# A change to a kernel

A Trainium2 kernel in Tile. Each change is traced through the code before it is run; then its result is given, and at the end why.

## The inputs

From the reference program:

~~~python
D_MODEL = 1024
BATCH = 1
SEQ = 1024
DEPTH = 2
HEAD_DIM = 64
A_HEADS = D_MODEL // (4 * HEAD_DIM)
IDX_HEADS = 4
IDX_DIM = 64
DSA_TOPK = 256
B_HEADS = D_MODEL // (2 * HEAD_DIM)
B_WIDTH = B_HEADS * HEAD_DIM
DECAY_LORA = 64
AAA_LORA = 64
GATE_LORA = 128
GN_EPS = 64e-5
C_HEADS = D_MODEL // (4 * HEAD_DIM)
CMP_LEN = 32
CMP_STRIDE = 16
CMP_HID = 256
SEL_LEN = 64
SEL_TOPN = 16
WIN = 512
Q_BLOCK = 128
ROPE_THETA = 10000.0
NORM_EPS = 1e-6
NEG = -1e30
MIX_WIDTH = A_HEADS * HEAD_DIM + B_WIDTH + C_HEADS * HEAD_DIM
A_COLS = (A_HEADS * HEAD_DIM, HEAD_DIM, HEAD_DIM, IDX_HEADS * IDX_DIM, IDX_DIM, IDX_HEADS)
B_COLS = (B_WIDTH, B_WIDTH, B_WIDTH, DECAY_LORA, AAA_LORA, GATE_LORA)
C_COLS = (C_HEADS * HEAD_DIM, 6 * HEAD_DIM, 3 * C_HEADS)
IN_COLS = sum(A_COLS) + sum(B_COLS) + sum(C_COLS)
FFN_HIDDEN = ((8 * D_MODEL // 3 + 255) // 256) * 256
kernel_name = 'hymba_dsa_rwkv7_nsa_block'
_first_inputs = setup_inputs
_narrow_inputs = setup_inputs
~~~

The reference program's inputs, by name, type and shape:

~~~text
x: float32 [1, 1024, 1024]
c: float32 [1, 1024]
ada_w: float32 [2, 1024, 6144]
ada_b: float32 [2, 6144]
norm1_g: float32 [2, 1024]
w_in: float32 [2, 1024, 3152]
dsa_q_g: float32 [2, 64]
dsa_k_g: float32 [2, 64]
rwkv_mu: float32 [2, 1792]
rwkv_w0: float32 [2, 512]
rwkv_w2: float32 [2, 64, 512]
rwkv_a0: float32 [2, 512]
rwkv_a2: float32 [2, 64, 512]
rwkv_g2: float32 [2, 128, 512]
rwkv_k_k: float32 [2, 512]
rwkv_k_a: float32 [2, 512]
rwkv_r_k: float32 [2, 8, 64]
rwkv_ln_w: float32 [2, 512]
rwkv_ln_b: float32 [2, 512]
nsa_q_g: float32 [2, 64]
nsa_k_g: float32 [2, 64]
nsa_pe: float32 [2, 2, 32, 64]
nsa_w1: float32 [2, 2, 2048, 256]
nsa_w2: float32 [2, 2, 256, 64]
w_out: float32 [2, 1024, 1024]
norm2_g: float32 [2, 1024]
ffn_wi: float32 [2, 1024, 5632]
ffn_wo: float32 [2, 2816, 1024]
~~~

## The kernel

This version passes the check below. Parts that the changes do not touch are left out, as marked.

~~~python
# ... lines 1 to 4 stand in the diff
import concourse.bacc as bacc
import concourse.bass as bass
import concourse.tile as tile
from concourse import mybir
from concourse._compat import with_exitstack
F32 = mybir.dt.float32
F32R = mybir.dt.float32r
BF16 = mybir.dt.bfloat16
I32 = mybir.dt.int32
I8 = mybir.dt.int8
# ... lines 15 to 17 left out
PSUM = bass.MemoryType.PSUM
DRAM = bass.MemoryType.DRAM
L = 2
T = 1024
D = 1024
HF = 512
NB = 8
# ... lines 25 to 58 left out
NV = _o
# ... lines 60 to 100 left out
def rope_tables():
    half = np.arange(32, dtype=np.float32) / np.float32(32)
    inv = np.power(np.float32(10000.0), -half).astype(np.float32)
# ... lines 104 to 106 left out
def lay_out(inp):
    f = lambda n: np.asarray(inp[n])
    A = {}
# ... lines 110 to 112 left out
    vec = np.zeros((L, 128, NV), np.float32)
# ... lines 114 to 155 left out
class Held:
    def __init__(self, weave, tag, key, make):
        self.weave, self.tag, self.key, self.make = weave, tag, key, make
        self.touches, self.end, self.got = 0, 0.0, None
# ... lines 160 to 171 left out
class Stream:
    def __init__(self, prio, time, turn, gen, scope):
        self.prio, self.time, self.turn, self.gen = prio, time, turn, gen
        self.enter(scope)
    def enter(self, scope):
        self.scope, self.step, self.tiles, self.children = scope, 0, 0, 0
class Weave:
    def __init__(self, bufs, plan=None):
        self.bufs, self.plan = bufs, plan
        self.free, self.ready, self.live = {}, {}, []
        self.held, self.used, self.gaps = {}, {}, {}
        self.spare = {tag: [(0.0, i) for i in range(n)] for tag, n in bufs.items()}
        self.cur = Stream(0, 0.0, 0, None, "first")
        self.events, self.due, self.tiles = {}, {}, []
    def now(self):
        return self.free.get("PE", 0.0)
    def tile(self, tag, make):
        c = self.cur
        h = Held(self, tag, (c.scope, c.tiles), make)
        c.tiles += 1
        return h
# ... lines 193 to 210 left out
    def done(self, h, t):
        h.end = max(h.end, t)
# ... lines 213 to 216 left out
    def place(self, eng, t, cost):
        gaps, end = self.gaps.setdefault(eng, []), self.free.get(eng, 0.0)
# ... lines 219 to 227 left out
        self.free[eng] = s + cost
        return s + cost
    def issue(self, eng, cost, args, outs):
        hs = []
        for a in list(args) + list(outs):
            h = self.held.get(a.tensor.name)
            if h and h not in hs:
                hs.append(h)
        for h in hs:
            self.touch(h)
        t = max([self.ready.get(a.tensor.name, 0.0) for a in args] + [h.since for h in hs] + [0.0])
        if eng == "PE":
            t = self.free[eng] = max(t, self.now()) + cost
        elif eng == "D":
            t += cost
        else:
            t = self.place(eng, t, cost)
        for a in outs:
            self.ready[a.tensor.name] = t + LAT.get(eng, 0.0)
        for h in hs:
            self.done(h, t)
    def lifetimes(self):
# ... lines 250 to 255 left out
        for scope, ev in self.events.items():
            peak = {}
            at = ev[-1][0]
# ... lines 259 to 270 left out
    def fits(self, s):
        need = self.plan.need.get((s.scope, s.step), {})
        free = {tag: n - self.used.get(tag, 0) for tag, n in self.bufs.items()}
# ... lines 274 to 301 left out
        return max(self.ready.get(a.tensor.name, 0.0) for a in w)
    def add(self, prio, gen, scope=None):
        c = self.cur
        c.children += 1
        self.live.append(Stream(prio, self.now(), len(self.live) + 1e-3, gen, scope or (c.scope, "child", c.children)))
    def enter(self, *scope):
        self.cur.enter(scope)
    def run(self, *streams):
# ... lines 310 to 312 left out
        while self.live:
            now = self.now()
            ready = sorted((s for s in self.live if s.time <= now + 1e-9), key=lambda s: (s.prio, s.turn))
            s = next((s for s in ready if not self.plan or self.fits(s)), None)
            if idle > 1000 and ready:
                s = ready[0]
            if s is None:
                later = [s.time for s in self.live if s.time > now + 1e-9]
                if later:
                    self.free["PE"] = min(later)
                    continue
                idle = 2000
                continue
            self.cur = s
            try:
                w = next(s.gen)
            except StopIteration:
                self.live.remove(s)
                continue
            n += 1
            s.time, s.turn = self.when(w), n
            idle += 1
            if not isinstance(w, (int, float)):
                s.step += 1
# ... lines 337 to 373 stand in the diff
        SG.update({n: "d" for n in ("lora", "rwraw", "rwa", "xr", "nsq", "nt", "nex", "kex", "qss", "hl", "hh", "x", "rot", "rt", "cos", "sin", "z", "iq", "q", "T1", "T2",
                                    "dsq", "kd", "o_in", "olo", "ohi", "lead", "sg", "actlo", "acthi", "gdhi", "gdlo", "rghi", "rglo")})
    AHEAD, RAWA = 2, 2
# ... lines 377 to 383 stand in the diff
        cnt[0] += 1
        return f"{s}_{cnt[0]}"
# ... lines 386 to 420 stand in the diff
    def b8(ap):
        return ap[:, None, :].to_broadcast([128, 8, 64])
    def v8(t):
# ... lines 424 to 427 left out
    halves = (up, dn)
    def mm(o, l, r, start=True, stop=True, **kw):
        o, l, r = flat(o), flat(l), flat(r)
# ... lines 431 to 449 stand in the diff
    class Feed:
        def __init__(self, items):
            self.items, self.raw, self.split = list(items), [], []
        def load(self, n):
            while len(self.raw) < n and self.items:
                src, w, *led = self.items.pop(0)
                raw = slot("wraw")
                dst = raw[:, :w]
                if len(src.shape) == 3:
                    dst = dst.rearrange("p (k n) -> p k n", k=src.shape[1])
                SY.dma_start(dst, src)
                self.raw.append((raw, w, bool(led)))
        def ahead(self, n=AHEAD):
            self.load(1)
            while len(self.split) < n and self.raw:
                raw, w, led = self.raw.pop(0)
                self.split.append(split(raw, w, "w", G))
# ... lines 467 to 473 left out
    def split(t, w, name, eng):
        hi, lo = slot(name + "hi", F32R), slot(name + "lo", F32R)
        S.activation(hi[:, :w], t[:, :w], AF.Copy)
        eng.tensor_tensor(lo[:, :w], t[:, :w], hi.bitcast(F32)[:, :w], op=ALU.subtract)
# ... lines 478 to 489 left out
        V.tensor_scalar(i, x.bitcast(I32), 1, None, op0=ALU.logical_shift_right)
        V.tensor_scalar(y.bitcast(I32), i, -1.0, float(0x5F3759DF), op0=ALU.mult, op1=ALU.add)
        for _ in range(3):
# ... lines 493 to 497 left out
        ps = pst(name)
# ... lines 499 to 503 left out
        ps = pst(name)
# ... lines 505 to 509 left out
        ps = pst(name)
# ... lines 511 to 513 left out
    flags = set()
    def until(*names):
        while not flags.issuperset(names):
            yield 0.5
    def urgent(gen):
        key = nm("urgent")
        box = []
        def run():
            box.append((yield from gen))
            flags.add(key)
        def get():
            yield from until(key)
# ... lines 526 to 538 stand in the diff
        first = l == 0
        gk = [(g, k) for k in range(8) for g in range(4)] if first else [(g, k) for g in range(4) for k in range(8)]
        loads = []
        def load():
            if gk:
                g, k = gk.pop(0)
                t = slot("ada" if l or rnd else "ada0")
                SY.dma_start(t, A["ada"][l, k, 4 * rnd + g])
                loads.append((g, k, t))
        for _ in range(ahead):
            load()
        if first:
            ps = pst("mod")
            while loads:
                yield [x[2] for x in loads[:4]]
                for g, k, t in loads[:4]:
                    mm(ps[32 * g:32 * g + 1], sc_[:, k:k + 1], t, start=k == 0, stop=k == 7, skip_group_check=True)
# ... lines 556 to 559 left out
        else:
            acc = []
            while loads:
                g, k, t = loads.pop(0)
                yield t
                if k == 0:
                    acc.append(slot("macc"))
                    V.tensor_scalar(acc[g], t, sc_[:, k:k + 1], None, op0=ALU.mult)
                else:
                    V.scalar_tensor_tensor(acc[g], t, sc_[:, k:k + 1], acc[g], op0=ALU.mult, op1=ALU.add)
                load()
            yield acc[3]
            ps = pst("mod")
            for g in range(4):
                mm(ps[32 * g:32 * g + 1], K["one"], acc[g], skip_group_check=True)
        for g in range(4):
            S.copy(rows[32 * g:32 * g + 1], ps[32 * g:32 * g + 1])
        yield rows
        ps = turn(rows, "modT")
        v = lambda t: t.rearrange("p (g j) -> p j g", g=4)
        c0 = rnd * 16
# ... lines 581 to 587 stand in the diff
    qsp = {(l, h): {n: dram(f"q{l}{h}{n}", (128, 4, HF)) for n in "CI"} for l, h in LH}
    osp = {(l, h): [dram(f"o{l}{h}{k}") for k in range(KT)] for l, h in LH}
    class Squares:
        def __init__(self):
            self.acc = None
        def add(self, x):
            sq = slot("nsq")
            S.activation(sq, x, AF.Square)
            if self.acc is None:
                self.acc = sq
            else:
                V.tensor_tensor(self.acc, self.acc, sq, op=ALU.add)
    def gains(l, gname, sc):
        a = small(8, "ncol")
        V.scalar_tensor_tensor(a, mod[l][:, sc:sc + 8], 1.0, vec[l][:, VEC[gname]:VEC[gname] + 8], op0=ALU.add,
                               op1=ALU.mult)
        return a
    def norm(xt, sqs, a, b):
        acc = sqs.acc
        yield acc
        r = rsqrt(sums(acc, one, "ss"), 128, 1.0 / D, 1e-6, name="nex")
# ... lines 609 to 632 left out
    class Lead:
        def __init__(self, key, a, b):
            n = LEAD.get(key, 0)
            self.tag = "hh" if key[0] == "D" else "raw"
            self.n, self.a, self.b, self.act, self.left, self.seen = n, a, b, [], [], 0
            feed.lead = self
        def add(self, x):
            if not self.n:
                return
            k = len(self.act)
            a = self.a[:, k:k + 1]
            hh, hl = slot(self.tag, F32R), slot(self.tag, F32R)
            S.activation(hh, x, AF.Copy, scale=a)
            V.scalar_tensor_tensor(hl, x, a, hh.bitcast(F32), op0=ALU.mult, op1=ALU.subtract)
            self.act.append((hh, hl))
# ... lines 648 to 659 left out
        def end(self, get):
            if not self.n:
                return (yield from get())[0]
            row = slot("wb")
# ... lines 664 to 676 left out
        ps = pst("mm")
# ... lines 678 to 689 left out
    def x_rows(h, i):
        r = [slot("xr") for _ in range(4)]
        for j in range(4):
            t0 = (4 * h + j) * 128
            SY.dma_start(r[j], A["x"][t0:t0 + 128, i * 512:(i + 1) * 512])
        return r
    rows0 = [x_rows(0, 0), x_rows(0, 1)]
    const("sel")
    SY.dma_start(vecs, A["vec"][:, :layers])
    def load_x(h):
        xt = [slot("x") for _ in range(KT)]
        sqs = Squares()
        rows = [x_rows(1, 0)] if h else rows0
        for k in range(KT):
            if k == 4 and h:
                rows.append(x_rows(1, 1))
            r = rows[k // 4]
# ... lines 707 to 715 left out
        return xt, sqs
    class Layer:
        pass
    LY = []
# ... lines 720 to 732 stand in the diff
        V.tensor_scalar(y.ha0, v("a0", 4), 0.5, None, op0=ALU.mult)
        V.tensor_scalar(y.hka, v("ka", 4), 0.5, None, op0=ALU.mult)
        V.tensor_scalar(y.oka, y.hka, -1.0, 1.0, op0=ALU.mult, op1=ALU.add)
        LY.append(y)
    def low_rank(l, h, x):
        y = LY[l]
        for i, rw in enumerate(halves):
            raw, t = slot("rwraw"), slot("rwa", F32R)
            for q in halves:
                SY.dma_start(raw[q], A["rwa"][l, rw])
# ... lines 743 to 747 left out
            for p in range(4):
# ... lines 749 to 755 left out
                zsp[l, h][n] = dram(f"z{l}{h}{n}")
                SY.dma_start(zsp[l, h][n], u)
# ... lines 758 to 778 left out
    def rope_into(dst, src, cs, sn, rows=slice(0, 128)):
# ... lines 780 to 783 left out
        V.tensor_tensor(t[rows], src[rows], cs[rows], op=ALU.mult)
        G.tensor_tensor(r[rows], r[rows], sn[rows], op=ALU.mult)
        V.tensor_tensor(dst[rows], t[rows], r[rows], op=ALU.add)
# ... lines 787 to 803 left out
    def proj(l, h, spills, get, lead=None):
# ... lines 805 to 824 left out
        def c_keys(nme, g):
            def consume(ps):
# ... lines 827 to 831 left out
                def post():
# ... lines 833 to 835 left out
                    rows = up if nme == "T2" else slice(0, 128)
# ... lines 837 to 948 left out
        for i, n in enumerate(names):
            if lead and i == lead.n:
                act = yield from lead.end(get)
            elif i == 0 and not lead:
                act, _ = yield from get()
# ... lines 954 to 970 left out
    def load_q(l, kind, b):
        h, j = divmod(b, 4)
        rows = up if kind == "C" else dn
# ... lines 974 to 979 left out
    def index(l, h):
        y = LY[l]
        yield from until(("tm", l, h), ("idx", l, h), *[("iq", l, h, i) for i in range(4)])
        blocks = [b for b in range(4 * h, 4 * h + 4) if b >= 2]
# ... lines 984 to 1020 left out
    def topk(l, h, blocks):
# ... lines 1022 to 1025 left out
        cn, sg, tg, tg2, tau, need = (tk("cn", 2 * nb), tk("sg"), tk("tg"), tk("tg2"), tk("tau"), tk("need"))
# ... lines 1027 to 1036 left out
        def count(segs, th, src):
# ... lines 1038 to 1049 left out
        V.tensor_tensor(tg, sg, tgt(0), op=ALU.mult)
        V.tensor_tensor(tg, tg, tgt(6), op=ALU.add)
# ... lines 1052 to 1067 left out
        for bit in range(30, -1, -1):
            V.tensor_scalar(tr, cur, 1 << bit, None, op0=ALU.bitwise_or)
            if bit:
                if fine:
                    V.tensor_scalar(nt, tr, -(1 << 31), None, op0=ALU.bitwise_or)
                for i, ci, c, t, n in fine:
                    S.activation(junka[:, :n], t, AF.Sign, bias=nt.bitcast(F32)[:, i:i + 1],
                                 accum_out=cn[:, c:c + 1])
# ... lines 1076 to 1091 left out
        V.tensor_tensor(cur.bitcast(F32), cur.bitcast(F32), nt.bitcast(F32), op=ALU.mult)
        V.tensor_tensor(tau, cur.bitcast(F32), sg, op=ALU.mult)
        for i, ci, c, t, n in seg:
            V.tensor_scalar(t, t, sg[:, i:i + 1], None, op0=ALU.mult)
            V.tensor_scalar(upper(i, ci, t, n), t, tau[:, i:i + 1], 0.0, op0=ALU.is_gt, op1=ALU.add,
                            accum_out=cn[:, c:c + 1])
# ... lines 1098 to 1113 left out
    def compress(l, h):
# ... lines 1115 to 1118 left out
        for j in range(2):
# ... lines 1120 to 1155 left out
            for hh in range(2):
# ... lines 1157 to 1164 left out
                gh.append(o)
            yield gh + [w2]
            if j == 0:
                cs, sn = small(32, "ccos", F32, 1)[:, :n], small(32, "csin", F32, 1)[:, :n]
                t0 = 31 + 16 * 31 * h
                for t, m in ((cs, "cos"), (sn, "sin")):
                    SY.dma_start(t[up], A[m][up, t0:t0 + 16 * (n - 1) + 1:16])
# ... lines 1172 to 1178 left out
                G.memset(ones[up, :128], 1.0)
# ... lines 1180 to 1182 left out
                r = rsqrt(ps2[:, :n], n, 1.0 / 64, 1e-6)
                for q in range(2):
                    V.tensor_copy(kr[q * 32:(q + 1) * 32], kg[(q ^ 1) * 32:((q ^ 1) + 1) * 32])
                V.tensor_tensor(kg[up], kg[up], cs[up], op=ALU.mult)
# ... lines 1187 to 1193 stand in the diff
                if h:
                    S.activation(kt[:, 32:63], y.kcmp[0].bitcast(F32)[:, :31], AF.Copy)
                z = 63 if h else 31
                S.activation(kt[:, z:z + 1], ident[:, 0:1], AF.Copy, scale=0.0)
            else:
# ... lines 1199 to 1205 stand in the diff
            yield
        flags.add(("cmp", l, h))
    def pv(po, st, v, pt, last):
        for i in range(2):
            mm(po[i * 64:(i + 1) * 64, :256], v, pt[:, i * 256:(i + 1) * 256], start=not st, stop=last,
               skip_group_check=True)
        st.append(0)
    def attend(l, b, kind, q12, vcol, blocks, bias, s0, gate, po, st, final):
        y = LY[l]
        runs = []
        for kb in blocks:
            if runs and kb // 4 == runs[-1][0] // 4:
                runs[-1].append(kb)
            else:
                runs.append([kb])
# ... lines 1221 to 1223 left out
        for hh in range(4):
            scl = y.rst[:, b, s0 + hh:s0 + hh + 1]
            m2 = small(2, "m2")
            pss = []
            for i, run in enumerate(runs):
                n = len(run) * 128
                ps = pst("at")
                c0 = (run[0] % 4) * 128
                d0 = 128 if n == 128 and c0 == 384 else 0
# ... lines 1233 to 1237 left out
                if mask is not None:
                    p = slot("p")
                    V.tensor_tensor_reduce(p[:, :n], ps[:, d0:d0 + n], mask, 1.0, -BIG, op0=ALU.add, op1=ALU.max,
                                           accum_out=m2[:, i:i + 1])
# ... lines 1242 to 1249 left out
            row = []
# ... lines 1251 to 1292 left out
    def nsa(l, b, q12):
# ... lines 1294 to 1300 left out
        ps = pst("cm")
# ... lines 1302 to 1308 left out
        V.tensor_reduce(mc, pv4, axis=AX.X, op=ALU.max)
# ... lines 1310 to 1330 left out
        for br in range(2):
            kind, vcol = (("nsl", 64), ("nwn", 128))[br]
            blocks = range(b + 1) if br == 0 else range(max(0, b - 4), b + 1)
# ... lines 1334 to 1354 left out
    def att_needs(kind, l, b):
        qs = [("q", l, b // 4), ("tm", l, b // 4)]
        if kind == "C":
            return qs + [(n, l, b // 4) for n in ("nsl", "nwn", "cmp")]
        return qs + [("dsa", l, b // 4)] + ([("topk", l, b // 4)] if b >= 2 else [])
    def att_worker(tasks):
        q12 = {}
        while tasks:
            kind, l, b = t = tasks.pop(0)
            wv.enter("att", l, kind, b)
            yield 0.0
            yield from until(*att_needs(*t))
            if t not in q12:
                q12[t] = load_q(l, kind, b)
            if tasks and tasks[0][1] == l and tasks[0][2] // 4 == b // 4:
                q12[tasks[0]] = load_q(tasks[0][1], tasks[0][0], tasks[0][2])
            yield from (nsa if kind == "C" else dsa)(l, b, q12.pop(t))
            flags.add(("att", kind, l, b))
# ... lines 1373 to 1379 stand in the diff
    cc = lambda hh, j: slice(hh * 256 + j * 64, hh * 256 + j * 64 + 64)
    ct_ = lambda hh, j: slice(j * 128 + hh * 64, j * 128 + hh * 64 + 64)
# ... lines 1382 to 1388 stand in the diff
    def blocks16(t):
        return bass.AP(tensor=t.tensor, offset=t.offset, ap=[[1040, 64], [64, 16], [1, 16]])
    def invert16(d, inv, key):
        d = flat(d)
        tm, o = slot("dg512"), slot("dg64")
        view = lambda t, at, *ap: bass.AP(tensor=t.tensor, offset=t.offset + at, ap=[[t.ap[0][0], 64], *map(list, ap)])
# ... lines 1395 to 1397 left out
        at, pair = 68, view(o, 0, [2, 4], [1, 2])
        for a, b, x in ((2, 35, 3), (18, 1, 2)):
            s = 16 if x == 3 else 1
            V.tensor_tensor(pair, view(d, a, [at, 4], [s, 2]), view(d, b, [at, 4], [0, 2]), op=ALU.mult)
            V.tensor_tensor(view(d, x, [at, 4], [s, 2]), view(d, x, [at, 4], [s, 2]), pair, op=ALU.add)
        yield d
        for n in (4, 8):
# ... lines 1405 to 1408 left out
            for dst, x in ((mid, d), (m12, o)):
                for i in range(g):
                    at, p = 34 * n * i, view(tm, n ** 3 * i, [n * n, n], [n, n], [1, n])
                    if x is d:
                        V.tensor_tensor(p, view(d, at + n, [16, n], [0, n], [1, n]),
                                        view(d, at + 17 * n, [0, n], [1, n], [16, n]), op=ALU.mult)
                    else:
                        V.tensor_tensor(p, view(d, at, [16, n], [0, n], [1, n]),
# ... lines 1417 to 1422 left out
    def rw_unit(l, p, hf):
        y = LY[l]
        key, low, inv = ("inv", l, p, hf), lows[len(units) % NBUF], invs[len(units) % NBUF]
# ... lines 1426 to 1437 left out
        V.tensor_tensor_scan(g, K["rst"], lw, 0.0, op0=ALU.mult, op1=ALU.add)
        gi = slot("gi")
        S.activation(gi, g, AF.Exp, scale=-1.0)
        S.activation(g, g, AF.Exp)
        sq = slot("sq")
        S.activation(sq, k, AF.Square, scale=vc(l, "kk", p))
        yield sq
        rn = rsqrt(sums(sq), 128, None, None, clampmin=1e-24, name="ex")
        f, kt = slot("f"), slot("k2")
        V.tensor_scalar(f, bt, y.hka[:, p:p + 1], y.oka[:, p:p + 1], op0=ALU.mult, op1=ALU.add)
        V.tensor_tensor(kt, k, f, op=ALU.mult)
# ... lines 1449 to 1457 left out
        kw = [n4(bk[i])[:, :, 64 - 64 * i:128 - 64 * i] for i in range(2)]
        ps = cast(rn)
# ... lines 1460 to 1504 left out
        ps = pst("bc")
# ... lines 1506 to 1520 left out
        ps = pst("av")
# ... lines 1522 to 1560 left out
        G.tensor_tensor(v8(dg), b8(K["id64"]), gcb, op=ALU.mult)
# ... lines 1562 to 1578 left out
                    mm(ps[halves[hh], 256 + j * 64:256 + j * 64 + 64], bkt[i][:, ct_(hh, j)], UV[i][:, ct_(hh, j)])
            V.tensor_tensor(par4(MT, i), f4(ps[:, :256]), par4(dg, i), op=ALU.add)
            S.copy(par4(NN, i), f4(ps[:, 256:]))
        yield MT, NN
# ... lines 1583 to 1589 stand in the diff
                if hf == 1:
                    break
                dst = nsb
                y.S[p] = nsb
# ... lines 1594 to 1600 left out
        for i in range(2):
            G.memset(sd[i], 0.0)
# ... lines 1603 to 1611 left out
        py = pst("Y")
# ... lines 1613 to 1625 left out
        V.tensor_reduce(sm_, y8, axis=AX.X, op=ALU.add)
# ... lines 1627 to 1639 left out
        S.activation(o, turn(yy), AF.Identity, scale=vc(l, "lnw", p), bias=vc(l, "lnb", p))
        G.tensor_tensor(o, o, f, op=ALU.add)
        yield gd
        G.tensor_tensor(o, o, gd, op=ALU.mult)
# ... lines 1644 to 1676 left out
    def ffn(l, h):
# ... lines 1678 to 1702 left out
        get = urgent(norm(xt, sqs, lead.a, lead.b))
        act, left = None, lead.n
        for grp in groups:
# ... lines 1706 to 1725 left out
            for fo in range(KT):
# ... lines 1727 to 1732 left out
                if grp is groups[-1] and l + 1 == layers and fo == KT // 2 - 1:
                    wv.add(PR["main"] - 0.5, store(h, xt, 0))
        if l + 1 < layers:
            return spills(l + 1, h, xt), urgent(norm(xt, sqs, lead.a, lead.b)), lead
        wv.add(PR["main"], store(h, xt, 1))
        return None
    def store(h, xt, kh):
        for j in range(4):
# ... lines 1741 to 1750 left out
            SY.dma_start(out[t0:t0 + 128, kh * 512:(kh + 1) * 512], r)
    seq = [("D", 0, 0), ("D", 0, 1)]
    for l in range(layers):
        for h in range(2):
            seq.append(("F", l, h))
            if l + 1 < layers:
                seq.append(("D", l + 1, h))
    feed = Feed([i for k, l, h in seq for i in (items_D(l, h) if k == "D" else items_F(l, h))])
    PR = dict(**{} or dict(index=1, topk=0, cmp=2, att=2, rw=3, rw2=4, lora=2, mod=7, main=8))
# ... lines 1760 to 1766 stand in the diff
            S.activation(blocks[:, x], K["blkw"][:, x.start // 4:x.start // 4 + 1].to_broadcast([128, 64]), AF.Copy)
        for dt, *names in ((BF16, "mask"), (BF16, "msi", "cmpv"), (BF16, "cmpb"), (BF16, "rst"), (I8, "lev", "levT")):
            conv(dt, *names)
            yield
        z = slot("zero")
        G.memset(z, 0.0)
        for t in invs:
            for n, at in ((128, 0), (2, 128 * HF)):
                SY.dma_start(bass.AP(tensor=t.tensor, offset=t.offset + at, ap=[[HF, n], [1, HF]]), z[:n])
    def start(h):
# ... lines 1777 to 1779 left out
        yield from until(("mod", 0, 0))
        act = yield from urgent(norm(xt, sqs, gains(0, "n1", 8), mod[0][:, 0:8]))()
        def get():
            yield from ()
            return act
        X[0, h] = spills(0, h, xt), get
        flags.add(("pre", h))
    def main():
        for kind, l, h in seq:
            wv.enter(kind, l, h)
            yield 0.0
            if kind == "D":
# ... lines 1792 to 1796 left out
    def mods():
        yield from until(("v0",0,0))
        for l in range(layers):
# ... lines 1800 to 1804 left out
    aq = [t for l in range(layers) for h in range(2) for t in
          [("C", l, b) for b in range(4 * h, 4 * h + 4)] + [("A", l, b) for b in range(4 * h, 4 * h + 4)]]
    rq = [(l, p, h) for l in range(layers) for h in range(2) for p in range(4)]
    wv.run((PR["main"], start(0)), (PR["mod"], consts_()), (PR["main"], start(1)), (PR["main"], main()), (PR["mod"], mod_round(0, 0, 16)), *[(PR["att"], att_worker(aq)) for _ in range(NA)],
           (PR["rw"], rw_worker(rq)), (PR["rw2"], rw_worker(rq, lambda t: (t[0], t[2]) in ((0,0),(1,0),(1,1)))),
           (PR["mod"], mods()))
    return None if plan else wv.lifetimes()
# ... lines 1812 to 1827 stand in the diff
    import concourse.tile as _tile
    from concourse import mybir as _mybir
    from concourse.bass_utils import run_bass_kernel_spmd as _run
    arr = lay_out(inputs)
    nc = _bacc.Bacc("TRN2", target_bir_lowering=False, num_devices=1)
    arrays, A = {}, {}
    for n in _NAMES:
        arrays[f"in_{n}_dram"] = arr[n]
        A[n] = nc.dram_tensor(f"in_{n}_dram", arr[n].shape, _mybir.dt.from_np(arr[n].dtype), kind="ExternalInput").ap()
    out = nc.dram_tensor("out_0_dram", (T, D), F32, kind="ExternalOutput").ap()
    with _tile.TileContext(nc, schedule_with_timeline_sim=True) as tc:
        block_kernel(tc, A, out)
    r = _run(nc, [arrays], core_ids=[0])
    return r.results[0]["out_0_dram"].reshape(1, T, D)
~~~

## The check

Each version is built for the chip and then run in the instruction-level simulator with its race detector on. The run must end, and the outputs must be finite and agree with the reference within bounds. A version can fail by a data race, a semaphore race, a deadlock, NaN or inf, wrong values, a read of memory that it has not written, or a refusal by the build. The simulator fills memory that was never written with NaN and refuses most reads of bytes that still belong to an earlier tile. Tile gives a tile its slot at its first write; tiles of one tag take their slots in the order in which the code first writes them, while other ready work may be reordered; a deadlock over slots is found when the kernel is built. The race detector takes semaphore waits and drains, with what follows from them, as order. Queue order serves between TensorE's matmuls and transposes, except in the row-tile case below; on another engine it does not order a compute instruction's write after an earlier compute instruction's read, whatever the distance. It also counts as data races, when nothing orders them, two engines on one PSUM bank and 32-partition quadrant, reads included; two matmuls from different row tiles of one tiling mode into one bank and quadrant; and two Pool instructions in which different Q7 cores both read or both write the same 16 partitions, the cores being counted from each operand's start partition. A wait on an engine's compute instruction covers its earlier compute instructions. Most reads of SBUF or PSUM bytes last written under another tensor's name are refused, padding included.

## Change 1, to the kernel above

~~~diff
--- before.py
+++ after.py
@@ -1,4 +1,5 @@
 import bisect
+import heapq
 import math
 from contextlib import ExitStack
 import numpy as np
@@ -337,37 +338,242 @@
                 idle = 0
 class Plan:
     pass
-LAT = {"PE": 0.1, "V": 0.12, "S": 0.2, "G": 0.15, "D": 2.0}
+LAT = {"PE": 0.17, "V": 0.1, "S": 0.1, "G": 0.1, "D": 0.0}
+def cost_of(key, name, aps, kw):
+    n = max(x.free_size() if callable(x.free_size) else x.free_size for x in aps[:2])
+    psum = any(x.space == PSUM for x in aps[:3])
+    acc = "accum_out" in kw
+    if key == "V":
+        if psum:
+            return 0.1 + n / 860.0 + (0.1 if acc else 0.0)
+        if name == "tensor_scalar":
+            return 0.2 + n / 1250.0 + (0.2 if acc else 0.0)
+        if name == "tensor_tensor_scan":
+            return 1.25
+        return 0.22 + n / 820.0
+    if key == "S":
+        return 0.18 + n / 1180.0 + (0.19 if acc else 0.0)
+    if key == "G":
+        return 0.12 + n / 417.0 if name == "tensor_tensor" else 0.1 + n / 1000.0
+    a, b = aps[:2]
+    plain = all(len(x.ap) <= 2 and x.ap[0][1] == 128 for x in (a, b))
+    return 0.34 if plain else 0.59
 class Timed:
-    def __init__(self, eng, key, weave):
-        self.eng, self.key, self.weave = eng, key, weave
+    def __init__(self, eng, key, weave, program):
+        self.eng, self.key, self.weave, self.program = eng, key, weave, program
     def __getattr__(self, name):
         f = getattr(self.eng, name)
         def call(*a, **k):
             a, k = [flat(x) for x in a], {n: flat(x) for n, x in k.items()}
             aps = [x for x in a + list(k.values()) if isinstance(x, bass.AP)]
             outs = [aps[0]] + ([k["accum_out"]] if "accum_out" in k else [])
+            c = cost_of(self.key, name, aps, k)
             n = max(x.free_size() if callable(x.free_size) else x.free_size for x in aps[:2])
-            slow = any(x.space == PSUM for x in aps[:2]) or name not in ("tensor_copy", "tensor_scalar")
-            if self.key == "V":
-                c = 0.07 + n / (960.0 if slow else 1920.0) + (0.25 if "accum_out" in k else 0.0)
-            elif self.key == "S":
-                c = 0.1 + n / 1200.0 + (0.1 if "accum_out" in k else 0.0)
-            elif self.key == "G":
-                c = 0.05 + n / (420.0 if name == "tensor_tensor" else 270.0)
+            self.weave.issue(self.key, 2.0 + n / 390.0 if self.key == "D" else c, aps, outs)
+            if self.program is not None:
+                self.program.add(self.key, name, a, k, aps, outs, c)
             else:
-                c = n / 390.0
-            self.weave.issue(self.key, c, aps, outs)
-            return f(*a, **k)
+                f(*a, **k)
         return call
+class Born:
+    def __init__(self, pool, shape, dt, name, tag, place):
+        self.pool, self.shape, self.dt, self.name, self.tag, self.place = pool, shape, dt, name, tag, place
+        self.recs, self.before, self.constant = [], None, False
+class Rec:
+    __slots__ = ("key", "name", "a", "k", "cost", "deps", "n", "users", "pe", "func")
+def spread(offset, dims, unit):
+    m = (1 << unit) - 1
+    for step, count in dims:
+        have = 1
+        while step and have < count:
+            more = min(have, count - have)
+            m |= m << (more * step * unit)
+            have += more
+    return m << (offset * unit)
+class Program:
+    def __init__(self):
+        self.recs, self.born, self.places, self.masks = [], {}, {}, {}
+        self.touched = {}
+    def bear(self, ap, pool, shape, dt, name, tag, place):
+        b = self.born[ap.tensor.name] = Born(pool, shape, dt, name, tag, place)
+        b.before = self.places.get(place)
+        self.places[place] = b
+    def region(self, ap, born):
+        key = (ap.offset, ap.ap, str(ap.dtype), born.pool == "dram", tuple(ap.tensor.shape))
+        got = self.masks.get(key)
+        if got is None:
+            if born.pool == "dram":
+                got = (1, spread(ap.offset, ap.ap, 1))
+            else:
+                row = 1
+                for x in ap.tensor.shape[1:]:
+                    row *= x
+                unit = {BF16: 2, I8: 1}.get(ap.dtype, 4)
+                p, c = divmod(ap.offset, row)
+                step, count = ap.ap[0]
+                parts = spread(p, [(step // row, count)], 1)
+                got = (parts, spread(c, ap.ap[1:], unit))
+            self.masks[key] = got
+        return got
+    def add(self, key, name, a, k, aps, outs, cost, pe=None):
+        r = Rec()
+        r.key, r.name, r.a, r.k, r.cost, r.pe = key, name, a, k, cost, pe
+        r.n, r.deps, r.users = len(self.recs), set(), []
+        r.func = a[2] if key == "S" and name == "activation" else None
+        wrote = {id(x) for x in outs}
+        for ap in aps:
+            born = self.born.get(ap.tensor.name)
+            if born is None:
+                continue
+            writes = id(ap) in wrote or (ap is aps[0])
+            own = self.touched.setdefault(ap.tensor.name, ([], []))
+            if born.pool == "ps":
+                hit = False
+                for e, w, eng in own[0]:
+                    if w or writes:
+                        r.deps.add(e)
+                        hit = True
+                if writes:
+                    own[0].clear()
+                if not hit and born.before is not None:
+                    r.deps.update(born.before.recs)
+                own[0].append((r.n, writes, key))
+            else:
+                p, m = self.region(ap, born)
+                hit = False
+                for side in ((0, 1) if writes else (0,)):
+                    keep = []
+                    for e in own[side]:
+                        if e[1] & p and e[2] & m and e[0] != r.n:
+                            r.deps.add(e[0])
+                            hit = True
+                            if writes and not e[1] & ~p and not e[2] & ~m:
+                                continue
+                        keep.append(e)
+                    own[side][:] = keep
+                if not hit and born.before is not None:
+                    r.deps.update(born.before.recs)
+                if writes:
+                    assert not born.constant
+                    own[0].append((r.n, p, m))
+                elif born.pool != "const" or len(born.recs) < 400:
+                    own[1].append((r.n, p, m))
+                else:
+                    born.constant = True
+            born.recs.append(r.n)
+        r.deps.discard(r.n)
+        self.recs.append(r)
+    def order(self):
+        recs = self.recs
+        missing = [len(r.deps) for r in recs]
+        for r in recs:
+            for d in r.deps:
+                recs[d].users.append(r.n)
+        free = {e: 0.0 for e in ("PE", "V", "S", "G", "D")}
+        cells = [[0.0] * 4 for _ in range(4)]
+        ready = {e: [] for e in free}
+        coming = {e: [] for e in free}
+        at = [0.0] * len(recs)
+        wire, table = 0.0, None
+        for r in recs:
+            if not missing[r.n]:
+                heapq.heappush(coming[r.key], (0.0, r.n))
+        done, out = 0, []
+        while done < len(recs):
+            best = None
+            for e in free:
+                if ready[e]:
+                    t = free[e]
+                elif coming[e]:
+                    t = max(free[e], coming[e][0][0])
+                else:
+                    continue
+                if best is None or t < best[0]:
+                    best = (t, e)
+            t, e = best
+            while coming[e] and coming[e][0][0] <= t:
+                heapq.heappush(ready[e], heapq.heappop(coming[e])[1])
+            n = heapq.heappop(ready[e])
+            r = recs[n]
+            if e == "PE":
+                rows, cols, c = r.pe
+                s = t
+                for i in range(*rows):
+                    for j in range(*cols):
+                        s = max(s, cells[i][j])
+                for i in range(*rows):
+                    for j in range(*cols):
+                        cells[i][j] = s + c
+                free[e] = s + (c if rows[1] - rows[0] == 4 and cols[1] - cols[0] == 4 else 0.015)
+                end = s + c
+            elif e == "D":
+                s = t
+                free[e] = t + r.cost
+                size = r.a[0].free_size() * r.a[0].partition_size() * 4
+                wire = max(wire, free[e]) + size / 390e3
+                end = wire + 1.7
+            else:
+                s, c = t, r.cost
+                if r.func in (AF.Exp, AF.Silu) and r.func != table:
+                    table, c = r.func, c + 1.28
+                end = s + c
+                free[e] = end - (0.05 if e == "V" else 0.02)
+            out.append((s, n))
+            done += 1
+            for u in r.users:
+                v = recs[u]
+                at[u] = max(at[u], s + 0.001 if e == "PE" and v.key == "PE" else end + LAT[e])
+                missing[u] -= 1
+                if not missing[u]:
+                    heapq.heappush(coming[v.key], (at[u], u))
+        self.span = max(free.values())
+        out.sort()
+        return [recs[n] for _, n in out]
+    def issue(self, tc, order, pools, inputs):
+        nc = tc.nc
+        engines = {"PE": nc.tensor, "V": nc.vector, "S": nc.scalar, "G": nc.gpsimd, "D": nc.sync}
+        made = {}
+        def real(x):
+            if not isinstance(x, bass.AP):
+                return x
+            name = x.tensor.name
+            t = made.get(name)
+            if t is None:
+                b = self.born.get(name)
+                if b is None:
+                    t = inputs[name]
+                elif b.tag is None:
+                    t = pools[b.pool].tile(b.shape, b.dt, name=b.name)
+                else:
+                    t = pools[b.pool].tile(b.shape, b.dt, name=b.name, tag=b.tag, bufs=1)
+                made[name] = t
+            h = t.tensor if t.dtype == x.dtype else t.bitcast(x.dtype).tensor
+            return bass.AP(tensor=h, offset=x.offset, ap=x.ap)
+        with tc.manual_schedule():
+            for r in order:
+                getattr(engines[r.key], r.name)(*[real(x) for x in r.a], **{n: real(x) for n, x in r.k.items()})
+def open_pools(ctx, tc):
+    return dict(const=ctx.enter_context(tc.tile_pool(name="const", bufs=1)),
+                s=ctx.enter_context(tc.tile_pool(name="s", bufs=1)),
+                sm=ctx.enter_context(tc.tile_pool(name="sm", bufs=1)),
+                ps=ctx.enter_context(tc.tile_pool(name="ps", bufs=8, space=PSUM)),
+                dram=ctx.enter_context(tc.tile_pool(name="dram", bufs=1, space=DRAM)))
 @with_exitstack
-def trace(ctx: ExitStack, tc: tile.TileContext, A, out, layers=L, plan=None):
+def trace(ctx: ExitStack, tc: tile.TileContext, A, out, layers=L, plan=None, program=None):
     nc = tc.nc
-    cp = ctx.enter_context(tc.tile_pool(name="const", bufs=1))
-    sp = ctx.enter_context(tc.tile_pool(name="s", bufs=1))
-    sm = ctx.enter_context(tc.tile_pool(name="sm", bufs=4))
-    pp = ctx.enter_context(tc.tile_pool(name="ps", bufs=8, space=PSUM))
-    dp = ctx.enter_context(tc.tile_pool(name="dram", bufs=1, space=DRAM))
+    pools = open_pools(ctx, tc)
+    turns = {}
+    def new(pool, shape, dt, name, tag=None, bufs=1):
+        if tag is not None and bufs > 1:
+            n = turns[pool, tag] = turns.get((pool, tag), -1) + 1
+            tag = f"{tag}_{n % bufs}"
+        if tag is None:
+            t = pools[pool].tile(list(shape), dt, name=name)
+        else:
+            t = pools[pool].tile(list(shape), dt, name=name, tag=tag, bufs=1)
+        if program is not None:
+            program.bear(t, pool, list(shape), dt, name, tag, (pool, tag or name))
+        return t
     SB = dict(s=50, d=34, w=8)
     SG = {n: "w" for n in ("wraw", "wlo", "whi")} if "w" in SB else {}
     if "d" in SB:
@@ -377,7 +583,7 @@
     PT = {'mm':'mm','tm':'mm','ss':'mm','rb':'mm','xt':'mm','out':'mm'}
     PB = dict(ps=6,mm=2)
     wv = Weave({**SB, **PB}, plan)
-    V, S, G, SY = (Timed(e, k, wv) for e, k in ((nc.vector, "V"), (nc.scalar, "S"), (nc.gpsimd, "G"), (nc.sync, "D")))
+    V, S, G, SY = (Timed(e, k, wv, program) for e, k in ((nc.vector, "V"), (nc.scalar, "S"), (nc.gpsimd, "G"), (nc.sync, "D")))
     PE = nc.tensor
     cnt = [0]
     def nm(s):
@@ -386,35 +592,35 @@
     def slot(name, dt=F32):
         tag = SG.get(name, "s")
         name = nm(name)
-        return wv.tile(tag, lambda tag: sp.tile([128, 1024 if dt == BF16 else HF], dt, name=name, tag=tag, bufs=1))
+        return wv.tile(tag, lambda tag: new("s", [128, 1024 if dt == BF16 else HF], dt, name, tag))
     def pst(name="ps"):
         tag = PT.get(name, "ps")
         name = nm(name)
-        return wv.tile(tag, lambda tag: pp.tile([128, HF], F32, name=name, tag=tag, bufs=1))
+        return wv.tile(tag, lambda tag: new("ps", [128, HF], F32, name, tag))
     def small(w, name="sm", dt=F32, bufs=6):
-        return sm.tile([128, w], dt, name=nm(name), tag=f"{name}", bufs=bufs)
+        return new("sm", [128, w], dt, nm(name), name, bufs)
     small_ = small
     K = {}
     def const(*names):
         o, w = CN[names[0]][0], sum(CN[n][1] for n in names)
-        t = cp.tile([128, w], F32, name="c_" + names[0])
+        t = new("const", [128, w], F32, "c_" + names[0])
         SY.dma_start(t, A["const"][:, o:o + w])
         for n in names:
             K[n] = t[:, CN[n][0] - o:CN[n][0] - o + CN[n][1]]
     def conv(dt, *names):
         o, w = CN[names[0]][0], sum(CN[n][1] for n in names)
-        t = cp.tile([128, w], dt, name="c_" + names[0])
+        t = new("const", [128, w], dt, "c_" + names[0])
         for c in range(0, w, HF):
             raw, n = slot("cv"), min(HF, w - c)
             SY.dma_start(raw[:, :n], A["const"][:, o + c:o + c + n])
             V.tensor_copy(t[:, c:c + n], raw[:, :n])
         for n in names:
             K[n] = t[:, CN[n][0] - o:CN[n][0] - o + CN[n][1]]
-    ct = cp.tile([128, 8], F32, name="ct")
+    ct = new("const", [128, 8], F32, "ct")
     SY.dma_start(ct, A["cT"])
     const("ident", "blkw", "one", "selq", "id64", "tgt", "odd")
     ident = K["ident"]
-    quart = cp.tile([128, 32], F32, name="quart")
+    quart = new("const", [128, 32], F32, "quart")
     V.tensor_tensor(quart, K["id64"][:, :32], K["id64"][:, 32:], op=ALU.add)
     def b4(ap):
         return ap[:, None, :].to_broadcast([128, 4, 128])
@@ -431,19 +637,33 @@
         n = 1
         for x in r.shape[1:]:
             n *= x
-        t = (max(n, 64) * 4 if r.dtype == F32 else max(n, 256 if r.dtype == F32R else 64)) / 2400.0
-        if l.shape[-1] == 1:
-            t = t / 4 + 0.01
-        elif l.shape[-1] <= 64:
-            t = t / 2 + 0.028
-        elif n < 128 and r.dtype == F32:
-            t *= 128 / max(n, 64)
-        wv.issue("PE", t, (l, r), (o,))
-        PE.matmul(o, l, r, start=start, stop=stop, **kw)
+        m = l.shape[-1]
+        if r.dtype == F32:
+            c = 2 * max(2 * n / 2400.0 + 0.0045, m * 0.00083 if m > 32 else 0.05)
+        else:
+            c = (n if n >= 256 else 4 * n) / 2400.0 + 0.0136
+        array(c, (o, l, r), l.base_partition(), l.shape[0], o.base_partition(), m)
+        if program is None:
+            PE.matmul(o, l, r, start=start, stop=stop, **kw)
+        else:
+            program.add("PE", "matmul", (o, l, r), dict(start=start, stop=stop, **kw), (o, l, r), (o,), c, cells)
     def transpose(o, i, rows=slice(0, 128)):
         o, i = flat(o), flat(i)
-        wv.issue("PE", 0.11 if i.shape[-1] == 128 else 0.06, (i,), (o,))
-        PE.transpose(o, i, ident[rows, rows])
+        c = max(2 * o.shape[-1] / 2400.0 + 0.003, 0.107 if i.shape[-1] > 64 else 0.06)
+        array(c, (o, i), i.base_partition(), i.shape[0], o.base_partition(), i.shape[-1])
+        if program is None:
+            PE.transpose(o, i, ident[rows, rows])
+        else:
+            aps = (o, i, ident[rows, rows])
+            program.add("PE", "transpose", aps, {}, aps, (o,), c, cells)
+    cells = None
+    def array(c, aps, r0, rn, c0, cn):
+        nonlocal cells
+        rows = (r0 // 32, min(4, r0 // 32 + (rn + 31) // 32))
+        cols = (c0 // 32, min(4, c0 // 32 + (cn + 31) // 32))
+        cells = rows, cols, c
+        share = (rows[1] - rows[0]) * (cols[1] - cols[0]) / 16
+        wv.issue("PE", c * (1 if share > 0.6 else 0.55 if share > 0.2 else max(share, 0.3)), aps[1:], aps[:1])
     def drain(gen):
         for _ in gen:
             pass
@@ -526,13 +746,13 @@
             return box[0]
         wv.add(-1, run())
         return get
-    vecs = cp.tile([128, layers, NV], F32, name="vec")
+    vecs = new("const", [128, layers, NV], F32, "vec")
     vec = [vecs[:, l] for l in range(layers)]
     def vc(l, n, i=0):
         return vec[l][:, VEC[n] + i:VEC[n] + i + 1]
-    sc_ = cp.tile([128, 8], F32, name="silu_c")
+    sc_ = new("const", [128, 8], F32, "silu_c")
     S.activation(sc_, ct, AF.Silu)
-    mod = [cp.tile([128, 48], F32, name=f"mod{l}") for l in range(layers)]
+    mod = [new("const", [128, 48], F32, f"mod{l}") for l in range(layers)]
     def mod_round(l, rnd, ahead):
         rows = slot("mrow")
         G.memset(rows, 0.0)
@@ -581,7 +801,7 @@
         V.tensor_tensor(v(mod[l][:, c0:c0 + 16]), ps.rearrange("p (j q) -> p j q", j=4)[:, :, 0:97:32],
                         v(vec[l][:, VEC["ada_b"] + c0:VEC["ada_b"] + c0 + 16]), op=ALU.add)
         flags.add(("mod", l, rnd))
-    dram = lambda n, shape=(128, HF): dp.tile(list(shape), F32, name=n)
+    dram = lambda n, shape=(128, HF): new("dram", shape, F32, n)
     LH = [(l, h) for l in range(layers) for h in range(2)]
     xsp = {(l, h): [dram(f"x{l}{h}{k}") for k in range(KT)] for l, h in LH}
     zsp = {(l, h): {} for l, h in LH}
@@ -720,13 +940,13 @@
     for l in range(layers):
         y = Layer()
         y.Q, y.tm, y.kst, y.score, y.sel, y.kcmp, y.vcmp = {}, {}, {}, {}, {}, {}, {}
-        y.pcol = cp.tile([128, 16], F32, name=f"pcol{l}")
-        y.rst = cp.tile([128, NB, 8], F32, name=f"rst{l}")
-        y.gsig = cp.tile([128, NB, 12], F32, name=f"gsig{l}")
-        y.tail = [cp.tile([128, 8], F32, name=f"tail{l}{j}") for j in range(2)]
+        y.pcol = new("const", [128, 16], F32, f"pcol{l}")
+        y.rst = new("const", [128, NB, 8], F32, f"rst{l}")
+        y.gsig = new("const", [128, NB, 12], F32, f"gsig{l}")
+        y.tail = [new("const", [128, 8], F32, f"tail{l}{j}") for j in range(2)]
         y.S = {}
         for n, w in (("omu", 15), ("hw0", 4), ("ha0", 4), ("hka", 4), ("oka", 4)):
-            setattr(y, n, cp.tile([128, w], F32, name=f"{n}{l}"))
+            setattr(y, n, new("const", [128, w], F32, f"{n}{l}"))
         v = lambda n, w: vec[l][:, VEC[n]:VEC[n] + w]
         V.tensor_scalar(y.omu, v("mu", 15), -1.0, 1.0, op0=ALU.mult, op1=ALU.add)
         V.tensor_scalar(y.hw0, v("w0", 4), 0.5, None, op0=ALU.mult)
@@ -1187,7 +1407,7 @@
                 V.tensor_tensor(kr[up], kr[up], sn[up], op=ALU.mult)
                 V.tensor_tensor(kg[up], kg[up], kr[up], op=ALU.add)
                 V.tensor_tensor(kg[up], kg[up], r[up], op=ALU.mult)
-                kt = y.kcmp[h] = cp.tile([128, 64], F32R, name=nm("kcmp"), tag="kcmp", bufs=3)
+                kt = y.kcmp[h] = new("const", [128, 64], F32R, nm("kcmp"), "kcmp", 3)
                 S.activation(kt[up, :n], kg[up], AF.Copy)
                 V.tensor_tensor(kr[up], kg[up], kt.bitcast(F32)[up, :n], op=ALU.subtract)
                 S.activation(kt[dn, :n], kr[up], AF.Copy)
@@ -1199,7 +1419,7 @@
                 ps = pst("vc")
                 for hh in range(2):
                     mm(ps[:n, :64], gh[hh], w2[:, hh * 64:(hh + 1) * 64], start=hh == 0, stop=hh == 1)
-                vcm = y.vcmp[h] = cp.tile([128, 64], F32, name=nm("vcmp"), tag="vcmp", bufs=3)
+                vcm = y.vcmp[h] = new("const", [128, 64], F32, nm("vcmp"), "vcmp", 3)
                 V.tensor_copy(vcm[:n], ps[:n, :64])
                 if h:
                     V.tensor_copy(vcm[32:63], y.vcmp[0][0:31])
@@ -1373,7 +1593,7 @@
     def rw_init(l):
         y = LY[l]
         for p in range(4):
-            y.S[p] = cp.tile([128, 64], F32, name=nm("S"), tag=f"S{p}", bufs=2)
+            y.S[p] = new("const", [128, 64], F32, nm("S"), f"S{p}", 2)
             G.memset(y.S[p], 0.0)
     c8 = lambda t: t.rearrange("p (c n) -> p c n", c=8)
     cs = [slice(j * 128, (j + 1) * 128) for j in range(4)]
@@ -1382,7 +1602,7 @@
     h2 = lambda hh: slice(hh * 256, hh * 256 + 256)
     par4 = lambda t, par: t.rearrange("p (j q n) -> p j q n", j=4, q=2)[:, :, par]
     NBUF = 3
-    lows, invs = ([dp.tile([16, 65, 64], F32, name=f"{n}{i}") for i in range(NBUF)] for n in ("low", "inv"))
+    lows, invs = ([dram(f"{n}{i}", (16, 65, 64)) for i in range(NBUF)] for n in ("low", "inv"))
     def rows64(t, i, hh=None):
         a = t[8 * i:8 * i + 8, 0:64] if hh is None else t[8 * i + 4 * hh:8 * i + 4 * hh + 4, 0:64]
         return a.rearrange("(h j) s t -> s h j t", h=2) if hh is None else a.rearrange("j s t -> s j t")
@@ -1583,7 +1803,7 @@
         sh = slot("sh")
         ps = pst("S")
         s_in = y.S[p]
-        nsb = cp.tile([128, 64], F32, name=nm("S"), tag=f"S{p}", bufs=2) if hf == 0 else None
+        nsb = new("const", [128, 64], F32, nm("S"), f"S{p}", 2) if hf == 0 else None
         for c in range(8):
             src = s_in if c == 0 else sh[:, (c - 1) * 64:c * 64]
             if c == 7:
@@ -1760,7 +1980,7 @@
     GATE = 0
     NA = 1
     X = {}
-    blocks = cp.tile([128, 128], F32R, name="blocks")
+    blocks = new("const", [128, 128], F32R, "blocks")
     def consts_():
         yield from until(("mod", 0, 0))
         for x in halves:
@@ -1812,16 +2032,21 @@
 def block_kernel(tc, A, out, layers=L):
     class Found(Exception):
         pass
-    nc = bacc.Bacc("TRN2", target_bir_lowering=False, num_devices=1)
-    B = {n: nc.dram_tensor(n, a.shape, F32, kind="ExternalInput").ap() for n, a in A.items()}
-    o = nc.dram_tensor("o", out.shape, F32, kind="ExternalOutput").ap()
-    try:
-        with tile.TileContext(nc) as first:
-            plan = trace(first, B, o, layers)
-            raise Found
-    except Found:
-        pass
-    trace(tc, A, out, layers, plan)
+    plan, program = None, None
+    for program in (None, Program()):
+        nc = bacc.Bacc("TRN2", target_bir_lowering=False, num_devices=1)
+        B = {n: nc.dram_tensor(n, a.shape, F32, kind="ExternalInput").ap() for n, a in A.items()}
+        o = nc.dram_tensor("o", out.shape, F32, kind="ExternalOutput").ap()
+        try:
+            with tile.TileContext(nc) as first:
+                plan = trace(first, B, o, layers, plan, program)
+                raise Found
+        except Found:
+            pass
+    inputs = {B[n].tensor.name: a for n, a in A.items()}
+    inputs[o.tensor.name] = out
+    with ExitStack() as ctx:
+        program.issue(tc, program.order(), open_pools(ctx, tc), inputs)
 _NAMES = ["x", "cT", "ada", "vec", "win", "wtm", "w1", "w2", "rwa", "rg2", "wout", "wi", "wo", "const", "cos", "sin"]
 def kernel(**inputs):
     import concourse.bacc as _bacc
~~~

### Trace

1. The diff in order.
 - Import: `heapq` is added.
 - Cost block: `LAT` changes, `cost_of` is new, and `Timed` gets `program`, so it either calls the engine or records.
 - `Born`, `Rec`, `spread`, `Program`: a record list, dependencies by tile region, a list scheduler, and an issue loop under `tc.manual_schedule()`.
 - `open_pools`: the same five pools (`const`, `s`, `sm`, `ps`, `dram`).
 - `trace`: `new` replaces each pool call. A tag with `bufs` above 1 becomes `tag_0..tag_{bufs-1}` in turn, each with one slot.
 - `slot`, `pst`, `small`, `const`, `conv`, and the tiles `ct`, `quart`, `vec`, `silu_c`, `mod`, `pcol`, `rst`, `gsig`, `tail`, `kcmp`, `vcmp`, `S{p}`, `blocks`, `low`, `inv`: all go through `new`, shapes unchanged.
 - `mm`, `transpose`, `array`: new PE costs; record or issue.
 - `block_kernel`: two dry traces, then `program.issue` into the real `tc`.

2. What the recorder must hold. The real build sees instructions in the order of `out`. Tile still derives waits from that order, so the question is whether `out` keeps every read after its write and every slot change after the last use.

3. Is `out` a topological order? A record enters `coming` only at `missing == 0`, with `at[u]` at least `end + LAT[e]`, or `s + 0.001` from PE to PE. It pops with `at <= t`, and `s >= t`. Example: V writes at s=10.0 with c=0.3, end 10.3, user at 10.4. A DMA starts at 5.0, `end = wire + 1.7`, so its user starts after 6.7. PE to PE: s=7.0, the user is not before 7.001. `free[e]` also exceeds s: V has `end - 0.05` with c at least 0.1. Every dependency goes to a strictly later start, and `out.sort()` keeps it.

4. PSUM tiles. Each access is taken over the whole tile: `if w or writes: r.deps.add(e)`, and a write clears the list and appends itself. Trip 1 of an accumulation: empty list, so `before.recs` is added. Trip 2 depends on trip 1; the last depends on the one before; the evacuation depends on the last; the next tile in that bank depends on every record of this one. Hence `start=True`, which clears written bits over the bank on the 32-partition quadrants it writes, as the Trainium skill's PSUM page states, cannot move across another group's matmul. Two reads of one bank by V and S get no edge here, but order is free for reads; keeping engines apart remains Tile's same-bank serialization.

5. SBUF regions. `region` splits the offset by the row length and forms a partition mask and a byte mask. `spread` for (step 16, count 5): have 1, 2, 4, then more=1, shift 1*16, giving 0,16,32,48,64. Zero steps leave the mask. A pair is in conflict if both masks meet; pruning needs `not e[1] & ~p and not e[2] & ~m`, full cover of an exact product. Units: BF16 2, I8 1, else 4, so a bitcast of F32 to I32 or F32R lands on the same bytes.

6. In-place operations, such as `V.tensor_tensor(self.acc, self.acc, sq, ...)`. The first operand is the write: it takes edges from writers and readers and stores `r.n`. The second may be the same object and counts as a write; `e[0] != r.n` skips itself. The real producer's edge is already in `r.deps`. `accum_out` stands in `outs`, and pointer `bias` and `scale` operands are reads through `k.values()`.

7. Slot reuse in SBUF. First write of a new tile: own lists empty, `hit` False, all of `born.before.recs` become dependencies. A second write to another region is also not hit, and takes them again. A hit leads back by chain to a record that took them. Could an access to the old tile be recorded after the new one's first write? For `slot` and `pst` the Weave hands out an indexed tag and frees it after the last touch; the deciding lines of `touch` and `spare` are left out.

8. Rotating tags. `kcmp` with 3: l0h0, l0h1, l1h0 take 0, 1, 2, and l1h1 takes 0, whose layer-0 reader (`y.kcmp[0]` at h=1) is done in layer 0. `S{p}` with 2: init 0, `nsb` 1, then layer 1 the same; the layer-0 state is last read at hf=1, before the layer-1 unit. `small` with 6 needs each tile to be dead by the time the sixth successor is written. `m2` comes once per head from one worker (`NA = 1`), dead within the head. `ncol` is made in FIFO order per half and layer. Other users of `small` stand in omitted lines, so this is not fully closed.

9. `assert not born.constant`. A const tile that has 400 records and a further read is frozen against writes. `ident` and `vec` are written once, early. `mod` is written in three rounds with few reads between. `rst` is written per half; the first half's reads are a few per head over 4 blocks of two kinds, which does not plainly reach 400. No printed count breaks it.

10. Does the real issue allocate legally? `real` calls `tile` at the first reference in `order`, with a private tag and `bufs=1`. Every record of the former tile precedes it by step 3, so its release never waits on a later instruction. No cycle over slots follows. Space: rotating tags split into as many single slots, each no larger than the former shared maximum.

11. Names. `born` is keyed by `ap.tensor.name`, and the dry input "vec" meets `new("const", ..., "vec")`. If both tensors bore one name, `SY.dma_start(vecs, A["vec"][:, :layers])` would resolve its source to the tile. The same pair of names already coexists in one `nc` in the former dry trace; whether Tile makes the tensor name distinct is not printed, and no conclusion rests on it.

12. DRAM tiles. Spills and `low`/`inv` get exact element masks, with read after write and write after read both kept. The zero fill of `invs` writes offset 0 for 128 rows and 128*512 for 2 rows, 66,560 elements, which is 16*65*64, so later block writes depend on it. The Trainium skill's DMA page says that one queue does not order a read after a write; the wait comes from Tile on the recorded order.

13. `block_kernel`: the first trip gives `plan` from lifetimes, the second fills `program` and returns None. `inputs` maps the second dry `nc`'s names to the real `A` and `out`. The pools close before the real context schedules.

14. Weighing. No certain fault appears. Open possibilities are a rotating `small` tile outlived by its sixth successor and the "vec" name. The riskiest new access is the first write into a reused slot in the reordered list; `r.deps.update(born.before.recs)` with the strictly later start times closes it. The forecast is a pass.

Verdict before the run: it passes the check (chance of passing: 69 in 100).

### Result

The version was refused by the build.

~~~text
AssertionError: Base partition must be 0, 32, or 64, got 96
  line 2028, in trace: wv.run((PR["main"], start(0)), (PR["mod"], consts_()), (PR["main"], start(1)), (PR["main"], main()), (PR["mod"], mod_round(0, 0, 16)), *[(PR["att"], att_worker(aq)) for _ in range(NA)],
  line 329, in run: w = next(s.gen)
  line 775, in mod_round: mm(ps[32 * g:32 * g + 1], sc_[:, k:k + 1], t, start=k == 0, stop=k == 7, skip_group_check=True)
  line 645, in mm: array(c, (o, l, r), l.base_partition(), l.shape[0], o.base_partition(), m)
~~~

## Trying a fix

The message says that a base partition may be 0, 32 or 64 and that 96 was given. In `mod_round` the first layer's four groups write `ps[32 * g:32 * g + 1]`. For g = 3 the output starts at 32 * 3 = 96. The matmul itself is the one the earlier version issued, and that version passes. Change 1 adds `o.base_partition()` in `mm`, only to find array cells for `array`, and that accessor refuses 96, so the trace stops before `PE.matmul`. The repair has to supply the start partition for all four quadrants. The offset divided by the tensor's row length gives it, as `region` already computes with `divmod(ap.offset, row)`. `transpose` makes the same two calls and is mended too. Moving the fourth row would change the kernel instead.

~~~diff
--- before.py
+++ after.py
@@ -643,5 +643,5 @@
         else:
             c = (n if n >= 256 else 4 * n) / 2400.0 + 0.0136
-        array(c, (o, l, r), l.base_partition(), l.shape[0], o.base_partition(), m)
+        array(c, (o, l, r), start_part(l), l.shape[0], start_part(o), m)
         if program is None:
             PE.matmul(o, l, r, start=start, stop=stop, **kw)
@@ -651,5 +651,5 @@
         o, i = flat(o), flat(i)
         c = max(2 * o.shape[-1] / 2400.0 + 0.003, 0.107 if i.shape[-1] > 64 else 0.06)
-        array(c, (o, i), i.base_partition(), i.shape[0], o.base_partition(), i.shape[-1])
+        array(c, (o, i), start_part(i), i.shape[0], start_part(o), i.shape[-1])
         if program is None:
             PE.transpose(o, i, ident[rows, rows])
@@ -657,4 +657,6 @@
             aps = (o, i, ident[rows, rows])
             program.add("PE", "transpose", aps, {}, aps, (o,), c, cells)
+    def start_part(ap):
+        return ap.offset // math.prod(ap.tensor.shape[1:])
     cells = None
     def array(c, aps, r0, rn, c0, cn):
~~~

For g = 3 the offset is 96 rows of 512, so the helper returns 96 and `array` forms columns (3, 4), inside the 4 by 4 cells. The values feed only the cost model and the scheduler; operands stay as they were. The risk is what the early stop hid: the recorder has not run yet, so its key built from `ap.ap`, the name "vec", the rotating `small` tiles and the reordered issue are all untested. These leave the outcome moderately likely to pass. Chance of passing: 62 in 100.

The patched version passed the check.

The run confirms the cure for the check: with `start_part` the build completes, so neither the reordered program nor the name "vec" fails it, though the patched version was not run on a chip. The same matmuls and transposes are issued; no order is added and no part of the change is given up. The `transpose` hunk was not tested alone, so its need is not proven.

## Why change 1 failed

The rule comes from the message and belongs to the builder's helper. The Trainium skill's TensorE page lists all four quadrant starts as legal, so the helper is narrower than the chip's rule, and the matmul itself was not what was refused. Before the change, `mm` and `transpose` estimated their cost from shapes and, in `mm`, dtype, and neither printed cost line called the helper.

On a chip. The build refuses this version, so no program exists and nothing reaches a chip.

The trace in hindsight. No step visited the failing call. Step 1 covered it with "`mm`, `transpose`, `array`: new PE costs; record or issue", and steps 2 to 13 went on to the recorder, the slots and the names. The trace did not ask whether a cost estimate can refuse a kernel. The printed code showed the place: `o.base_partition()` is newly called on every matmul, and `ps[32 * g:32 * g + 1]` reaches the last quadrant. The helper's limit itself is first printed by the message.

Step 14's "No certain fault appears" is therefore false: this one is met in the dry trace, before `program.order()` runs. Step 13's "the first trip gives `plan` from lifetimes" is false for this version too: the first trip already makes the call, `except Found` does not catch the assertion, and `wv.lifetimes()` is never reached.

The two open possibilities, a `small` tile outlived by its sixth successor and the name "vec", stand in lines that the repair leaves alone. The patched version keeps them and passed, so neither makes this check fail.

To carry over. When a cost model or recorder newly calls a builder helper on every operand, run the helper over the extreme operands, here the matmul output starting at partition 96. An estimate that raises refuses the build as surely as an illegal instruction.
